# A change to a kernel

A Trainium2 kernel in raw Bass. Each change is traced through the code before it is run; then its result is given, and at the end why.

## The inputs

From the reference program:

~~~python
D_MODEL = 2048
BATCH = 1
SEQ = 256
DEPTH = 1
N_META = 16
CHUNK = 64
HG_CHUNK = 16
LEAD_PAD = CHUNK - N_META
EPS = 1e-6
NEG = -1e30
LB_FLOOR = 1e-30
HG_HEADS = 4
HG_KDIM = 128
HG_VDIM = 128
HG_KEY = HG_HEADS * HG_KDIM
HG_WIDTH = HG_HEADS * HG_VDIM
ML_HEADS = 4
ML_QK = 64
ML_V = 128
ML_QK_W = ML_HEADS * ML_QK
ML_WIDTH = ML_HEADS * ML_V
GATE_CAP = 15.0
SSM_HEADS = 16
SSM_HEADDIM = 64
SSM_WIDTH = SSM_HEADS * SSM_HEADDIM
SSM_STATE = 128
SSM_GROUPS = 4
SSM_BC = SSM_GROUPS * SSM_STATE
CONV_W = 4
CONV_CH = SSM_WIDTH + 2 * SSM_BC
D_MIX = HG_WIDTH + ML_WIDTH + SSM_WIDTH
IN_SPLITS = (HG_KEY, HG_KEY, HG_WIDTH, HG_WIDTH,
             ML_QK_W, ML_QK_W, ML_WIDTH, ML_WIDTH, ML_HEADS, ML_HEADS,
             SSM_WIDTH, CONV_CH, SSM_HEADS)
D_IN = sum(IN_SPLITS)
N_GROUPS_MOE = 4
EXPERTS_PER_GROUP = 8
N_EXPERTS = N_GROUPS_MOE * EXPERTS_PER_GROUP
TOP_K = 2
D_EXPERT = 512
MOE_BLOCK = 128
kernel_name = 'hymba_hgrn2_mlstm_ssd_hmoe'
~~~

The reference program's inputs, by name, type and shape:

~~~text
x: float32 [1, 256, 2048]
meta_tokens: float32 [16, 2048]
hg_lb_logits: float32 [1, 512]
norm_mix_w: float32 [1, 2048]
w_in: float32 [1, 2048, 6680]
hg_norm_w: float32 [1, 512]
ml_b_i: float32 [1, 4]
ml_b_f: float32 [1, 4]
ml_norm_w: float32 [1, 512]
ssm_conv_w: float32 [1, 4, 2048]
ssm_conv_b: float32 [1, 2048]
ssm_dt_bias: float32 [1, 16]
ssm_a_log: float32 [1, 16]
ssm_d: float32 [1, 16]
ssm_norm_w: float32 [1, 1024]
w_out: float32 [1, 2048, 2048]
norm_ffn_w: float32 [1, 2048]
moe_w_group: float32 [1, 2048, 4]
moe_b_group: float32 [1, 4]
moe_w_router: float32 [1, 4, 2048, 8]
moe_b_router: float32 [1, 4, 8]
moe_w1: float32 [1, 32, 2048, 512]
moe_w3: float32 [1, 32, 2048, 512]
moe_w2: float32 [1, 32, 512, 2048]
final_norm_w: float32 [2048]
~~~

## The kernel

This version passes the check below. Parts that the changes do not touch are left out, as marked.

~~~python
import numpy as np
import concourse.bass as bass
from concourse import mybir
from contextlib import ExitStack
class Steps:
    def __init__(self, eng, sem):
        self.eng, self.sem, self.n, self.reg, self.per = eng, sem, 0, None, 0
    def link(self, ins):
        ins.then_inc(self.sem, 1)
        self.n += 1
        self.eng.wait_ge(self.sem, self.n if self.reg is None else self.reg * self.per + self.n)
    def enter(self, reg, per):
        self.reg, self.per, self.before = reg, per, self.n
# ... lines 14 to 17 left out
def hymba_moe_layer(nc, x, meta_tokens, hg_lb_logits, norm_mix_w, w_in, hg_norm_w, ml_b_i, ml_b_f,
# ... lines 19 to 27 left out
    P = 128
    D = x.shape[2]
    NM = meta_tokens.shape[0]
    SEQ = x.shape[1]
    T = NM + SEQ
    KD = D // P
# ... lines 34 to 40 left out
    GRP, EPG = moe_w_router.shape[1], moe_w_router.shape[3]
    NE = GRP * EPG
    FE = moe_w1.shape[3]
    KF = FE // P
    NA = SEQ // P
    CAP = 32
    QR = P // CAP
    NB = SEQ // CAP
    NOV = (2 * SEQ) // (CAP + 1)
    NFB = (NB - 1) * NE
# ... lines 51 to 57 left out
    HQ, HF, HV, HG_, MQ, MK, MV, MO = 24, 28, 32, 36, 40, 42, 44, 48
# ... lines 59 to 67 left out
    PM, PF, PH_, PL, PS, PW, PB = 0, 16, 32, 36, 40, 48, 112
# ... lines 69 to 71 left out
    PW_ = WS0 + WS1 + WD
    ctx = ExitStack()
    with ctx:
        def sb(name, shape, dt=f32):
            return ctx.enter_context(nc.sbuf_tensor(name, shape, dt))
        def sem(name):
            return ctx.enter_context(nc.semaphore(name))
        RING = NSLOT * SLOT
# ... lines 80 to 82 left out
        hT = big[:, RING + KD * T:RING + 2 * KD * T].rearrange("p (k t) -> p k t", t=T)
# ... lines 84 to 90 left out
        MC = P // NM
# ... lines 92 to 124 left out
        ident = sb("ident", [P, P])
        ones = sb("ones", [P, T])
        before = sb("before", [P, P])
        mcaus = sb("mcaus", [P, PW_])
        LV = [1, 2, 4, 8, 16, 32, 64]
        mlev = sb("mlev", [P, len(LV), P])
        par_rows = CBr[:, 0:P]
        lb_rows = CBr[:, P:2 * P]
        epsc = sb("epsc", [P, 1])
        fss = sb("fss", [P, NA, 4])
        frs = sb("frs", [P, NA])
        par = sb("par", [P, P + 4])
# ... lines 137 to 144 stand in the diff
        ss3 = sb("ss3", [P, NA + 1])
        dg = EPb[:, 0:NA * P].rearrange("p (a c) -> p a c", a=NA)
        dgm = EPb[:, NA * P:NA * P + NM]
        sel16 = EPb[:, NA * P + NM:NA * P + 2 * NM]
        gpart = EPb[:, 3 * P:3 * P + T]
        Rb = sb("Rb", [P, T])
        gX = sb("gX", [NFD, T])
        gA = hv[0:NFD, 0, 0:T]
        gZ = sb("gZ", [NFD, T])
        gQ = hv[0:NFD, 1, 0:T]
        gL = hv[0:MLH, 2, 0:T]
        gG = sb("gG", [MLH, T])
        colc = sb("colc", [P, NT, 2 * NFD + MLH])
        pb = [ctx.enter_context(nc.psum_tensor(f"bank{i}", [P, 512], f32)) for i in range(8)]
# ... lines 159 to 161 left out
        E_AT = (2 * SLOT, 4 * SLOT, 0, RING + KD * T)
        def eslot(j):
            return big[:, E_AT[j]:E_AT[j] + ESLOT]
        def part(lo, n):
            return pflat[:, lo:lo + n]
        assert E_AT[3] + ESLOT - RING - 2 * KD * T == 3840
        h2 = big[:, RING:RING + NA * D].rearrange("p (a d) -> p a d", a=NA)
        u2 = part(3840, NA * D).rearrange("p (a d) -> p a d", a=NA)
        xs = part(7936, 512)
        xsT = part(8448, 512).rearrange("p (j g s) -> p j g s", j=4, g=QR)
        hs1 = part(8960, 512)
        ssb = part(9472, KF * CAP)
# ... lines 174 to 180 stand in the diff
        wT = part(13376, NA * P)
        fout = big[:, E_AT[0]:E_AT[0] + NA * D].rearrange("p (a d) -> p a d", a=NA)
        fsq = big[:, E_AT[1]:E_AT[1] + NA * D].rearrange("p (a d) -> p a d", a=NA)
        rat = [9792, 10816]
        def ro(n):
            rat[0] += n
            assert rat[0] <= rat[1]
            return pflat[:, rat[0] - n:rat[0]]
        RK = sb("RK", [P, NA, NE])
        WE = sb("WE", [P, NA, NE])
        io_r = sb("io_r", [P, NB * CAP])
        io_e = sb("io_e", [P, NE])
        io_c = sb("io_c", [P, NFB])
# ... lines 194 to 200 stand in the diff
        ov_e = sb("ov_e", [P, NOV], i32)
        ov_b = sb("ov_b", [P, NOV], i32)
        ov_n = sb("ov_n", [P, 1], i32)
# ... lines 204 to 206 left out
        LWID = [T if h <= 8 or h == 2 * P else 2 * P for h in LH]
        PAR_DMAS = 10
# ... lines 209 to 215 stand in the diff
            "xv_T xv_ev e_ready e_exp sq_ready sum_ready rs_ready ssm_gated hsig hg_gate hlin hln z_gate "
            "hv_T hv_ev lv_d lv_e ml_e ml_exp ml_o ml_abs ml_h mo_gate hg_done "
            "nw_in wr_ready t_ps t_ev u2_ev ss_sq fw_in oh_ready wo_ready xs_ps xs_ev xT_ps xT_ev "
            "h1_ps h3_ps h1_ev h3_ev hT_ps silu_ev hT_ready wt_ev y_ps ys_ev cb_ps y_acc "
            "f_sq f_g f_rs f_act f_sum f_rms ss_sum rms2 "
# ... lines 221 to 224 left out
        X_IN = [sem(f"tokens_in{a}") for a in range(NA)]
        meta_in = sem("meta_in")
# ... lines 227 to 236 stand in the diff
        ohg = ro(NA * GRP).rearrange("p (a c) -> p a c", a=NA)
# ... lines 238 to 250 stand in the diff
            dve.wait_ge(s["lg_ready"], 1)
            for a in range(NA):
# ... lines 253 to 271 stand in the diff
                last = V.max(me_[:, a, :], e8[:, a, :])
            step.link(last)
            for a in range(NA):
                V.max_index(ie[:, a, :], me_[:, a, :], e8[:, a, :])
            V.tensor_tensor(rt_ex[:, :, GRP:GRP + 1], me_[:, :, 1:2], me_[:, :, 0:1], ALU.subtract).then_inc(s["gmax"], 1)
            dve.wait_ge(s["gmax"], 1)
            step.link(V.tensor_copy(ief, ie[:, :, 0:2]))
            step.link(V.scalar_tensor_tensor(ief, bc(igf, [P, NA, 2]), float(EPG), ief, ALU.mult, ALU.add))
            for j in range(2):
                last = V.tensor_tensor(OH[:, :, j, :], io_e[:, 0:NE].unsqueeze(1).to_broadcast([P, NA, NE]),
# ... lines 282 to 293 stand in the diff
            step.link(V.reciprocal(w01[:, :, 0:1], wden))
            step.link(V.tensor_tensor(w01[:, :, 1:2], w01[:, :, 0:1], rt_ex[:, :, GRP:GRP + 1], ALU.mult))
# ... lines 296 to 298 left out
            for a in range(NA):
                last = V.scalar_tensor_tensor(WE[:, a, :], OH[:, a, 1, :], w01[:, a, 1:2], WE[:, a, :],
                                              ALU.mult, ALU.add)
            step.link(last)
        AHEAD = 4
        def further_passes(V, step, i0):
            if i0 == 0:
                for b in range(1, NB):
                    last = V.tensor_scalar(F_[:, (b - 1) * NE:b * NE], cnt[:, :], float(CAP * b), None, ALU.is_gt)
# ... lines 308 to 311 left out
            for i in range(i0, NOV, AHEAD):
                step.link(V.scalar_tensor_tensor(S_, O_, float(i), F_, ALU.is_equal, ALU.mult))
                for q, src in enumerate((io_c, io_b)):
                    step.link(V.scalar_tensor_tensor(Sj, S_, 1.0, src[:, :], ALU.mult, ALU.mult,
                                                     accum_out=ovf[:, q, i:i + 1]))
            if i0 == AHEAD - 1:
                V.tensor_copy(ov_e[:, :], ovf[:, 0, :])
                V.tensor_copy(ov_b[:, :], ovf[:, 1, :]).then_inc(s["ov_ready"], 1)
# ... lines 320 to 331 left out
        def _(sp):
# ... lines 333 to 335 left out
            sp.dma_start(wg[:, :, NFD:NFD + MLH],
                         w_in[0, :, C_IF:C_IF + MLH].rearrange("(k p) c -> p k c", p=P)).then_inc(s["gatew_in"], 16)
            sp.dma_start(wg[:, :, 0:MLH],
                         w_in[0, :, C_IF + MLH:C_Z].rearrange("(k p) c -> p k c", p=P)).then_inc(s["gatew_in"], 16)
            sp.dma_start(wg[:, :, MLH:NFD],
                         w_in[0, :, C_DT:C_DT + SSH].rearrange("(k p) c -> p k c", p=P)).then_inc(s["gatew_in"], 16)
            for c in range(1, (NIN + NOUT) // 2):
                if c == 12:
# ... lines 344 to 350 stand in the diff
                w, col = (w_in, COLS[2 * c]) if 2 * c < NIN else (w_out, P * (2 * c - NIN))
                sp.dma_start(wchunk(c % 2), columns(w, col)).then_inc((s["in_a"], s["in_b"])[c % 2], 16)
# ... lines 353 to 361 left out
            sp.wait_ge(s["t_ps"], 4 * NA)
# ... lines 363 to 378 left out
            sp.wait_ge(s["ov_ready"], 1)
            count = sp.value_load(ov_n[0:1, 0:1], min_val=0, max_val=NOV)
# ... lines 381 to 389 left out
            for a, q, done in ((0, 0, s["f_act"]), (0, 1, s["f_act"]), (1, 1, s["f_done"]), (1, 0, s["f_done"])):
                sp.wait_ge(done, 1 + (q if a == 0 else 1 - q))
                sp.dma_start(out[0, a * P:(a + 1) * P, q * 1024:(q + 1) * 1024],
                             fout[:, a, q * 1024:(q + 1) * 1024]).then_inc(s["out_sem"], 16)
            sp.wait_ge(s["out_sem"], 64)
        @block.gpsimd
        def _(pool):
# ... lines 397 to 400 left out
            V.affine_select(out=ident[:, :], in_=ident[:, :], compare_op=ALU.not_equal, fill=1.0, base=0,
                            pattern=[[-1, P]], channel_multiplier=1).then_inc(s["ident_ready"], 1)
# ... lines 403 to 414 left out
            V.tensor_tensor(sel16, selq[:, 0:NM], selq[:, NM:2 * NM], ALU.add).then_inc(s["selq_ready"], 1)
            step.link(V.memset(wg[:, :, NFD + MLH:32], 0.0))
            V.affine_select(out=before[:, :], in_=before[:, :], compare_op=ALU.is_gt, fill=0.0, base=0,
                            pattern=[[1, P]], channel_multiplier=-1)
            for c, n in ((0, P), (WS0, P), (WS0 + WS1, TL)):
                V.affine_select(out=mcaus[:, c:c + n], in_=mcaus[:, c:c + n], compare_op=ALU.is_ge, fill=0.0,
                                base=0, pattern=[[1, n]], channel_multiplier=-1)
            for li, h in enumerate(LV):
                m = mlev[:, li, :].rearrange("p (b r h) -> p b r h", r=2, h=h)[:, :, 1, :]
                step.link(V.memset(m, 1.0))
                step.link(V.affine_select(out=m, in_=m, compare_op=ALU.is_ge, fill=0.0, base=0,
                                          pattern=[[-2 * h, P // (2 * h)], [0, h]], channel_multiplier=1))
# ... lines 427 to 434 stand in the diff
            V.iota(io_b[:, :], pattern=[[CAP, NB - 1], [0, NE]], base=CAP, channel_multiplier=0,
                   allow_small_or_imprecise_dtypes=True).then_inc(s["iotas"], 1)
# ... lines 437 to 441 left out
            def spread_rows(dst, r0, n):
                return pool.dma_start(dst.rearrange("p r t -> p (r t)"),
                                      rows_d[r0:r0 + n, :].rearrange("r t -> (r t)").partition_broadcast(P))
            for p in range(SSH // 2):
                if p >= 3:
                    pool.wait_ge(s["e_ready"], p - 2)
                spread_rows(ssm_rows[p % 3], 2 * p, 2).then_inc(ssm_rows_in[p % 3], 16)
                if p == 2:
# ... lines 450 to 463 stand in the diff
            for j in range(6):
                a, d = j // 4, j % 4
                pool.wait_ge(s["y_acc"], count * 8 + (8 * (NE - 1) + j + 1))
                V.tensor_tensor(fout[:, a, d * 512:(d + 1) * 512], h2[:, a, d * 512:(d + 1) * 512],
                                fw[:, d * 512:(d + 1) * 512], ALU.mult).then_inc(s["f_g"], 1)
        @block.scalar
        def _(act):
# ... lines 471 to 474 left out
            for c in range(MC):
                act.dma_start(xmeta[NM * c:NM * (c + 1), :],
                              meta_tokens[:, c * (D // MC):(c + 1) * (D // MC)]).then_inc(meta_in, 16)
            par_dmas = [(par_rows[PF:PF + 16, :], norm_ffn_w[0].rearrange("(r c) -> r c", c=P)),
# ... lines 479 to 481 left out
                        (par_rows[PW:PW + 64, :], ssm_conv_w[0].rearrange("j (r c) -> (j r) c", c=P)),
                        (par_rows[PB:PB + 16, :], ssm_conv_b[0].rearrange("(r c) -> r c", c=P)),
# ... lines 484 to 490 stand in the diff
            act.wait_ge(s["params_zeroed"], 1)
            V.activation(spare[:, 0:1], epsc[:, :], ACT.Ln)
            def row_squares(a):
                src = xin[:, a, :] if a < NA else xmeta
                act.wait_ge(X_IN[a] if a < NA else meta_in, 16 if a < NA else 16 * MC)
                junk = big[:, RING + a * D:RING + a * D + (D if a < NA else D // MC)]
                V.activation(junk, src, ACT.Square, accum_out=ss3[:, a:a + 1]).then_inc(s["sums_in"], 1)
            def token_rows(i):
                a, g = i // 4, i % 4
                act.wait_ge(s["v_ev"], i + 1)
                V.activation(hT[:, 4 * g:4 * g + 4, NM + a * P:NM + (a + 1) * P],
                             pb[i % 4][:, :].rearrange("p (k t) -> p k t", k=4), ACT.Copy).then_inc(s["x_ev"], 1)
# ... lines 503 to 516 left out
            V.activation(Rb[:, :], Rb[:, :], ACT.Exp, scale=-0.5).then_inc(s["rms_ready"], 1)
            for dst, src in ((gcols[0:MLH, 0:1], ml_b_f), (gcols[MLH:NFD, 0:1], ssm_dt_bias),
                             (gcols[MLH:NFD, 1:2], ssm_a_log), (gcols[0:MLH, 2:3], ml_b_i)):
                act.dma_start(dst, src[0].rearrange("(r c) -> r c", c=1)).then_inc(s["gate_cols_in"], 16)
# ... lines 521 to 528 left out
            V.activation(gpart, pb[5][:, 0:T], ACT.Copy).then_inc(s["gate_sb"], 1)
# ... lines 530 to 532 left out
            V.activation(gL[:, :], pb[6][IG0:IG0 + MLH, 0:T], ACT.Tanh, scale=1.0 / 15, bias=gcols[0:MLH, 2:3]).then_inc(
                s["li_ready"], 1)
            act.wait_ge(s["fd_x"], 1)
            V.activation(gX[0:MLH, :], gX[0:MLH, :], ACT.Tanh, scale=1.0 / 15).then_inc(s["fd_tanh"], 1)
            act.wait_ge(s["fd_x"], 2)
            step.link(V.activation(gQ[:, :], gX[:, :], ACT.Abs))
            V.activation(gQ[:, :], gQ[:, :], ACT.Exp, scale=-1.0).then_inc(s["fd_e"], 1)
            act.wait_ge(s["em_t"], 1)
            V.activation(gZ[0:MLH, :], gZ[0:MLH, :], ACT.Exp, scale=-1.0).then_inc(s["em_exp"], 1)
# ... lines 542 to 548 left out
            def v_out(c):
                a, n = c % 3, TT[c % 3][1]
                act.wait_ge(s["hv_T"], c + 1)
                V.activation((hv, mv)[c // 3][0:n, a, :], pb[(7, 7, 7, 4, 5, 4)[c]][0:n, :],
                             ACT.Copy).then_inc(s["hv_ev"], 1)
            def x_out(m):
                a, part = m // 2, m % 2
                n = TT[a][1]
                act.wait_ge(s["xv_T"], m + 1)
                V.activation(xv[0:n, a, part * 512:(part + 1) * 512], pb[4 + m % 4][0:n, :],
                             ACT.Copy).then_inc(s["xv_ev"], 1)
# ... lines 560 to 564 left out
            def gate_exp(h):
                act.wait_ge(s["ml_e"], h + 1)
                V.activation(E2[:, h % 2, 0:WS0 + WS1], E2[:, h % 2, 0:WS0 + WS1], ACT.Exp, scale=-1.0)
                V.activation(E2[0:TL, h % 2, WS0 + WS1:PW_], E2[0:TL, h % 2, WS0 + WS1:PW_], ACT.Exp,
                             scale=-1.0).then_inc(s["ml_exp"], 1)
# ... lines 570 to 572 left out
            def squares(made, count, src, sq):
                act.wait_ge(made, count)
                V.activation(sq, src, ACT.Square).then_inc(s["sq_ready"], 1)
            def inverse_rms(no, tiles, rs):
                for g in range(4):
                    act.wait_ge(s["sum_ready"], 4 * no + g + 1)
                    last = V.activation(rs[:, g, :], pb[4 + g][:, 0:T], ACT.Ln, scale=1.0 / (P * tiles),
                                        bias=epsc[:, 0:1])
                step.link(last)
                V.activation(rs[:, :, :], rs[:, :, :], ACT.Exp, scale=-0.5).then_inc(s["rs_ready"], 1)
# ... lines 583 to 586 left out
            V.activation(proj[:, HF:HF + 4, :], proj[:, HF:HF + 4, :], ACT.Sigmoid, scale=-1.0).then_inc(s["hsig"], 1)
# ... lines 588 to 628 left out
            for u in range(40, 48):
# ... lines 630 to 640 left out
                if u == 47:
                    act.wait_ge(s["in_ev"], 4 + 48)
                    V.activation(proj[:, Z0 + 4:Z0 + 8, :], proj[:, Z0 + 4:Z0 + 8, :], ACT.Silu).then_inc(s["z_gate"], 1)
# ... lines 644 to 678 stand in the diff
                             pb[2][:, :].rearrange("t (p k) -> t k p", k=KF), ACT.Copy).then_inc(s["h1_ev"], 1)
            def silu(n):
                act.wait_ge(s["hT_ps"], n + 1)
                V.activation(ssb, pb[4][:, 0:KF * CAP], ACT.Silu).then_inc(s["silu_ev"], 1)
            def rows_y(n):
# ... lines 684 to 711 stand in the diff
            rows_y(count + (NE - 1))
            def square(j):
                a, d = j // 4, j % 4
                act.wait_ge(s["y_acc"], count * 8 + (8 * (NE - 1) + j + 1))
                V.activation(fsq[:, a, d * 512:(d + 1) * 512], h2[:, a, d * 512:(d + 1) * 512], ACT.Square,
                             accum_out=fss[:, a, d:d + 1]).then_inc(s["f_sq"], 1)
            def root(a):
                act.wait_ge(s["f_sum"], a + 1)
                V.activation(frs[:, a:a + 1], frs[:, a:a + 1], ACT.Sqrt, scale=1.0 / D, bias=epsc[:, 0:1]).then_inc(
# ... lines 721 to 729 left out
            for q in range(2):
                V.activation(fout[:, 0, q * 1024:(q + 1) * 1024], fout[:, 0, q * 1024:(q + 1) * 1024], ACT.Copy,
                             scale=frs[:, 0:1]).then_inc(s["f_act"], 1)
        @block.vector
        def _(dve):
# ... lines 735 to 739 left out
            V.tensor_copy(par[:, PM:PM + KD], pb[5][:, 0:KD]).then_inc(s["mix_ev"], 1)
# ... lines 741 to 749 left out
            for h in range(2):
                V.tensor_tensor(vT.rearrange("p (c h) t -> p h c t", h=2)[:, h, :, 0:NM],
                                pb[4][:, h * P:(h + 1) * P].rearrange("p (c t) -> p c t", c=MC),
                                par[:, PM:PM + KD].rearrange("p (c h) -> p h c", h=2)[:, h, :].unsqueeze(2).to_broadcast(
                                    [P, MC, NM]), ALU.mult).then_inc(s["v_ev"], 1)
# ... lines 755 to 760 left out
            V.tensor_copy(par[:, KD:P + 4], pb[7][:, KD:P + 4]).then_inc(s["par_ev"], 1)
            dve.wait_ge(s["par_ev"], 1)
            V.tensor_tensor(lb4[:, 0, :], par[:, P:P + 4], par[:, P:P + 4], ALU.subtract).then_inc(s["lb_diff"], 1)
# ... lines 764 to 786 left out
            V.tensor_scalar(gX[:, :], pb[6][0:NFD, 0:T], gcols[:, 0:1], None, ALU.add).then_inc(s["fd_x"], 1)
# ... lines 788 to 845 left out
            def level_scale(l):
                dve.wait_ge(s["lv_e"], l + 1)
                wl, wr_ = halves(W[l % 2], l)
                kl, _ = halves(proj[:, HF:HF + 4, :], l)
                _, qr = halves(proj[:, HQ:HQ + 4, :], l)
# ... lines 851 to 916 left out
            def gate_scores(h):
# ... lines 918 to 927 left out
                V.tensor_tensor(P2[0:TL, h % 2, WS0 + WS1:PW_], P2[0:TL, h % 2, WS0 + WS1:PW_],
                                mcaus[0:TL, WS0 + WS1:PW_], ALU.mult).then_inc(s["ml_pt"], 1)
# ... lines 930 to 1015 left out
            dve.wait_ge(s["in_ev"], 4 + NIN)
            for h in range(MLH):
# ... lines 1018 to 1024 stand in the diff
                V.tensor_tensor(hT[:, u, NM:T], hT[:, u, NM:T], pb[u % 4][:, 0:SEQ], ALU.add).then_inc(s["in_ev"], 1)
            routing(dve, V, step)
            def tokens_hot(n, e, b):
                for a in range(NA):
                    last = V.tensor_scalar(oh[:, a, :], io_r[:, bass.ds(b, CAP)], RK[:, a, bass.ds(e, 1)],
                                           rs2[:, a:a + 1], ALU.is_equal, ALU.mult)
                last.then_inc(s["oh_ready"], 1)
            def weights_hot(n, e, b):
                for a in range(NA):
                    last = V.tensor_scalar(wo[:, a, :].rearrange("p (g s) -> p g s", g=QR),
                                           io_r[:, bass.ds(b, CAP)].unsqueeze(1).to_broadcast([P, QR, CAP]),
# ... lines 1036 to 1041 stand in the diff
                              pb[3][:, :].rearrange("t (p k) -> t k p", k=KF)).then_inc(s["h3_ev"], 1)
            def gated(n):
                dve.wait_ge(s["silu_ev"], n + 1)
                V.tensor_tensor(hTb, ssb, pb[4][:, KF * CAP:2 * KF * CAP], ALU.mult).then_inc(s["hT_ready"], 1)
            def sums(n, first=False, part=range(8), banks=SUM_BANKS):
                if not first and part[0] == 0:
                    dve.wait_ge(s["y_acc"], n * 8)
                for j in part:
                    a, d = j // 4, j % 4
                    dve.wait_ge(s["cb_ps"], n * 8 + (j + 1))
                    V.tensor_tensor(h2[:, a, d * 512:(d + 1) * 512], h2[:, a, d * 512:(d + 1) * 512],
                                    pb[banks[j]][:, :], ALU.add).then_inc(s["y_acc"], 1)
            def spread_out(n):
                V.tensor_copy(wT, pb[4][:, 2 * KF * CAP:2 * KF * CAP + NA * P]).then_inc(s["wt_ev"], 1)
            tokens_hot(0, 0, 0)
            weights(dve, V, step)
# ... lines 1058 to 1077 stand in the diff
            for n in range(1, AHEAD):
                hidden3(n)
# ... lines 1080 to 1085 stand in the diff
                further_passes(V, step, n)
            with dve.Fori(AHEAD, NE - 3) as i:
# ... lines 1088 to 1093 stand in the diff
            hidden3(NE - 2)
            gated(NE - 2)
            sums(NE - 3)
            spread_out(NE - 2)
            dve.wait_ge(s["ov_ready"], 1)
            count = dve.value_load(ov_n[0:1, 0:1], min_val=0, max_val=NOV)
            sums(NE - 2)
            with dve.If(count > 0):
                with dve.Fori(0, count) as i:
                    e = dve.value_load(ov_e[0:1, bass.ds(i, 1)], min_val=0, max_val=NE - 1)
# ... lines 1104 to 1109 stand in the diff
                    sums(i + (NE - 1))
# ... lines 1111 to 1116 stand in the diff
            def mean(a):
                dve.wait_ge(s["f_sq"], 4 * a + 4)
                V.tensor_reduce(frs[:, a:a + 1], fss[:, a, :], AX.X, ALU.add).then_inc(s["f_sum"], 1)
# ... lines 1120 to 1122 left out
            sums(last, part=range(6), banks=LAST_BANKS)
            mean(0)
            sums(last, part=range(6, 8), banks=LAST_BANKS)
# ... lines 1126 to 1129 left out
            dve.wait_ge(s["y_acc"], count * 8 + 8 * NE)
            dve.wait_ge(s["fw_in"], 16)
            V.scalar_tensor_tensor(fout[:, 1, 1024:2048], h2[:, 1, 1024:2048], frs[:, 1:2], fw[:, 1024:2048],
                                   ALU.mult, ALU.mult).then_inc(s["f_done"], 1)
            dve.wait_ge(s["f_g"], 6)
            V.tensor_scalar(fout[:, 1, 0:1024], fout[:, 1, 0:1024], frs[:, 1:2], None, ALU.mult).then_inc(s["f_done"], 1)
        @block.tensor
        def _(pe):
            V = nc.tensor
            def product(outs, pairs, start=True, stop=True):
                n = len(pairs)
                for j, (a, b) in enumerate(pairs):
                    last = V.matmul(outs, a, b, start=start and j == 0, stop=stop and j == n - 1)
                return last
            pe.wait_ge(s["ident_ready"], 1)
            pe.wait_ge(s["mix_in"], 16)
            V.transpose(pb[5][:, 0:KD], par_rows[0:KD, :], ident[0:KD, 0:KD]).then_inc(s["mix_T"], 1)
# ... lines 1147 to 1167 left out
            V.transpose(pb[7][:, P:P + 4], lb_rows[0:4, :], ident[0:4, 0:4]).then_inc(s["par_T"], 1)
            def tile(u):
# ... lines 1170 to 1181 left out
                product(pb[u % 4][:, f:T], [(wchunk(c % 2)[:, k, u % 2 * P:(u % 2 + 1) * P], src[:, k, f:T])
                                            for k in range(KD)]).then_inc(s["in_tile"], 1)
# ... lines 1184 to 1281 left out
            for u in range(3):
                tile(u)
                if u == 1:
                    pe.wait_ge(s["uT_ready"], 1)
                    pe.wait_ge(s["gatew_in"], 48)
# ... lines 1287 to 1371 left out
            def by_rows(k):
                pe.wait_ge(s["in_ev"], 4 + NIN + k + 1)
# ... lines 1374 to 1383 stand in the diff
                if k == KD - 1:
                    last.then_inc(s["lg_ready"], 1)
# ... lines 1386 to 1401 left out
                by_rows(u - NIN - 1)
            by_rows(NOUT - 1)
# ... lines 1404 to 1412 stand in the diff
                    for g in range(QR):
                        last = V.matmul(pb[0][CAP * g:CAP * (g + 1), :], oh[:, a, :], u2[:, a, g * 512:(g + 1) * 512],
                                        start=a == 0, stop=a == NA - 1)
                last.then_inc(s["xs_ps"], 1)
            def turn_tokens(n):
                pe.wait_ge(s["xs_ev"], n + 1)
                for j in range(4):
                    last = V.transpose(pb[0][:, j * P:(j + 1) * P], xs[:, j * P:(j + 1) * P], ident[:, :])
                last.then_inc(s["xT_ps"], 1)
            def up(n, slots, counts, settled=None):
                pe.wait_ge(s["xT_ev"], n + 1)
# ... lines 1424 to 1446 left out
            def down(n, slot_, count, second=None):
                pe.wait_ge(s["hT_ready"], n + 1)
                pe.wait_ge(m_in[slot_], count)
# ... lines 1450 to 1457 left out
            def combine(n, first=False, banks=SUM_BANKS):
# ... lines 1459 to 1462 left out
                for j in range(8):
# ... lines 1464 to 1466 left out
                    V.matmul(pb[banks[j]][:, :], wT[CAP * g:CAP * (g + 1), a * P:(a + 1) * P],
                             ysb[CAP * g:CAP * (g + 1), :], start=True, stop=True).then_inc(s["cb_ps"], 1)
            def places(e):
                return [((3 * e + r) % 4, 16 * ((3 * e + r) // 4 + 1)) for r in range(3)]
            def one(n, at, ahead=True, before=True, settled=None, second=None, first=False):
# ... lines 1472 to 1475 left out
                if ahead:
                    turn_tokens(n + 1)
# ... lines 1478 to 1484 stand in the diff
            up(1, [places(1)[0][0], places(1)[1][0]], [places(1)[0][1], places(1)[1][1]])
            tokens(2)
# ... lines 1487 to 1497 left out
            pe.wait_ge(s["ov_ready"], 1)
            count = pe.value_load(ov_n[0:1, 0:1], min_val=0, max_val=NOV)
# ... lines 1500 to 1538 left out
~~~

## The check

Each version is built for the chip and then run in the instruction-level simulator with its race detector on. The run must end, and the outputs must be finite and agree with the reference within bounds. A version can fail by a data race, a semaphore race, a deadlock, NaN or inf, wrong values, a read of memory that it has not written, or a refusal by the build. The simulator fills memory that was never written with NaN and refuses most reads of bytes that still belong to an earlier tile.

## Change 1, to the kernel above

~~~diff
--- before.py
+++ after.py
@@ -137,8 +137,9 @@
         lb4 = sb("lb4", [P, 4, 4])
         wg = sb("wg", [P, KD, 32])
         gsel = sb("gsel", [P, IG0 + MLH])
-        wr = sb("wr", [P, KD, 36])
-        brow = sb("brow", [P, 36])
+        wr = sb("wr", [P, KD, 40])
+        brow = sb("brow", [P, 40])
+        nwc = sb("nwc", [P, KD])
         dB = sb("dB", [P, SSH])
         dcol = sb("dcol", [P, SSH // 2])
         gcols = sb("gcols", [NFD, 4])
@@ -174,7 +175,6 @@
         hTb = part(9600, KF * CAP)
         hs3 = part(9792, 512)
         ysb = part(10304, 512)
-        nwrow = part(10880, D)
         fw = part(10880, D)
         oh = part(13056, NA * CAP).rearrange("p (a s) -> p a s", a=NA)
         wo = part(13120, NA * P).rearrange("p (a c) -> p a c", a=NA)
@@ -194,7 +194,7 @@
         io_b = sb("io_b", [P, NFB])
         selq = sb("selq", [P, CAP])
         cnt = sb("cnt", [P, NE])
-        ss2 = sb("ss2", [P, NA, 4])
+        ss2 = sb("ss2", [P, NA, 5])
         rs2 = sb("rs2", [P, NA])
         ssum = sb("ssum", [P, NA])
         spare = sb("spare", [P, 2])
@@ -209,7 +209,7 @@
         HEADS_AT = [[e for e in range(SSH) if 3 + e * 12 // SSH == u] for u in range(16)]
         LEVELS_AT = [[-1, 0], [1, 2], [3, 4], [5, 6], [7, 8]]
         s = {n: sem(n) for n in (
-            "rs2 iotas gmax pairs ranks gmax_e ov_ready gatew_in f_done out_sem "
+            "rs2 iotas counted t3_ps gmax pairs ranks gmax_e ov_ready gatew_in f_done out_sem "
             "par_in routerw_in in_a in_b in_ev pool_steps "
             "ident_ready consts act_steps conv_done params_zeroed rms_ready gate_cols_in lb_diff lb_exp "
             "alog_exp gf_ready gcols_ready li_ready fd_x fd_tanh fd_e em_t em_exp in_tile conv_acc "
@@ -227,10 +227,11 @@
         ssm_rows_in = [sem(f"ssm_rows_in{j}") for j in range(3)]
         m_in = [sem(f"expert_in{j}") for j in range(4)]
         half_in = sem("second_half_in")
-        LG = GRP + NE
+        GW = 8
+        LG = GW + NE
         L = ro(NA * LG).rearrange("p (a c) -> p a c", a=NA)
         rt_ex = ro(NA * 5).rearrange("p (a c) -> p a c", a=NA)
-        g8, e8, mg, me_ = (ro(NA * 8).rearrange("p (a c) -> p a c", a=NA) for _ in range(4))
+        e8, mg, me_ = (ro(NA * 8).rearrange("p (a c) -> p a c", a=NA) for _ in range(3))
         ig, ie = (ro(NA * 8).bitcast(u32).rearrange("p (a c) -> p a c", a=NA) for _ in range(2))
         igf, gsum, wden = (ro(NA).rearrange("p (a c) -> p a c", a=NA) for _ in range(3))
         ief, w01 = (ro(NA * 2).rearrange("p (a c) -> p a c", a=NA) for _ in range(2))
@@ -238,13 +239,14 @@
         esel = ro(NA * NE).rearrange("p (a g e) -> p a g e", a=NA, g=GRP)
         OH = ro(NA * 2 * NE).rearrange("p (a j e) -> p a j e", a=NA, j=2)
         chosen = ro(NA * NE).rearrange("p (a e) -> p a e", a=NA)
-        F_, O_, S_, Sj = (part(10880 + i * NFB, NFB) for i in range(4))
-        ovf = part(10880 + 4 * NFB, 2 * NOV).rearrange("p (a c) -> p a c", a=2)
+        old = mlev[:, :, :].rearrange("p l c -> p (l c)")
+        F_, O_, S_, Sj = (old[:, i * NFB:(i + 1) * NFB] for i in range(4))
+        ovf = mcaus[:, 0:2 * NOV].rearrange("p (a c) -> p a c", a=2)
         def routing(dve, V, step):
             def bc(ap, shape):
                 return ap.to_broadcast(shape)
-            V.memset(g8, -3e38)
-            dve.wait_ge(s["ss_sq"], 4 * NA)
+            dve.wait_ge(s["iotas"], 1)
+            dve.wait_ge(s["ss_sq"], 5 * NA)
             V.tensor_reduce(ssum[:, :].unsqueeze(2), ss2[:, :, :], AX.X, ALU.add).then_inc(s["ss_sum"], 1)
             dve.wait_ge(s["rms2"], 1)
             step.link(V.reciprocal(rs2[:, :], rs2[:, :]))
@@ -253,19 +255,17 @@
                 last = V.scalar_tensor_tensor(L[:, a, :], pb[(4, 7)[a]][:, 0:LG], rs2[:, a:a + 1],
                                               brow[:, :], ALU.mult, ALU.add)
             step.link(last)
-            step.link(V.tensor_copy(g8[:, :, 0:GRP], L[:, :, 0:GRP]))
             for a in range(NA):
-                last = V.max(mg[:, a, :], g8[:, a, :])
+                last = V.max(mg[:, a, :], L[:, a, 0:GW])
             step.link(last)
             for a in range(NA):
-                last = V.max_index(ig[:, a, :], mg[:, a, :], g8[:, a, :])
+                last = V.max_index(ig[:, a, :], mg[:, a, :], L[:, a, 0:GW])
             step.link(last)
             step.link(V.tensor_copy(igf, ig[:, :, 0:1]))
             V.tensor_tensor(rt_ex[:, :, 0:GRP], L[:, :, 0:GRP], bc(mg[:, :, 0:1], [P, NA, GRP]), ALU.subtract)
-            dve.wait_ge(s["iotas"], 1)
             step.link(V.tensor_tensor(ohg, io_e[:, 0:GRP].unsqueeze(1).to_broadcast([P, NA, GRP]),
                                       bc(igf, [P, NA, GRP]), ALU.is_equal))
-            step.link(V.tensor_tensor(esel, L[:, :, GRP:LG].rearrange("p a (g e) -> p a g e", g=GRP),
+            step.link(V.tensor_tensor(esel, L[:, :, GW:LG].rearrange("p a (g e) -> p a g e", g=GRP),
                                       ohg.unsqueeze(3).to_broadcast([P, NA, GRP, EPG]), ALU.mult))
             step.link(V.tensor_reduce(e8, esel.rearrange("p a g e -> p a e g"), AX.X, ALU.add))
             for a in range(NA):
@@ -282,12 +282,12 @@
                                        bc(ief[:, :, j:j + 1], [P, NA, NE]), ALU.is_equal)
             step.link(last)
             V.tensor_tensor(chosen, OH[:, :, 0, :], OH[:, :, 1, :], ALU.add).then_inc(s["pairs"], 1)
-            dve.wait_ge(s["ranks"], 1)
+            dve.wait_ge(s["ranks"], NA)
             step.link(V.scalar_tensor_tensor(RK[:, :, :], pb[7][:, 0:NA * NE].rearrange("p (a e) -> p a e", a=NA), 1.0,
                                              chosen, ALU.add, ALU.mult))
-            step.link(V.tensor_scalar(RK[:, :, :], RK[:, :, :], -1.0, None, ALU.add))
         def weights(dve, V, step):
-            step.link(V.tensor_copy(cnt[:, :], pb[7][:, NA * NE:(NA + 1) * NE]))
+            dve.wait_ge(s["counted"], 1)
+            step.link(V.tensor_copy(cnt[:, :], pb[1][:, 0:NE]))
             dve.wait_ge(s["gmax_e"], 1)
             step.link(V.tensor_reduce(gsum, rt_ex[:, :, 0:GRP], AX.X, ALU.add))
             step.link(V.scalar_tensor_tensor(wden, rt_ex[:, :, GRP:GRP + 1], 1.0, gsum, ALU.add, ALU.mult))
@@ -344,7 +344,7 @@
                     sp.dma_start(wr[:, :, 0:GRP],
                                  moe_w_group[0].rearrange("(k p) g -> p k g", p=P)).then_inc(s["routerw_in"], 16)
                     for g in range(GRP):
-                        sp.dma_start(wr[:, :, GRP + g * EPG:GRP + (g + 1) * EPG],
+                        sp.dma_start(wr[:, :, GW + g * EPG:GW + (g + 1) * EPG],
                                      moe_w_router[0, g].rearrange("(k p) e -> p k e", p=P)).then_inc(s["routerw_in"], 16)
                 if c >= 2:
                     sp.wait_ge(s["in_tile"], 2 * c - 2)
@@ -427,8 +427,10 @@
                 last = V.affine_select(out=m, in_=m, compare_op=ALU.is_ge, fill=0.0, base=h - 1,
                                        pattern=[[2 * h, P // (2 * h)], [0, h]], channel_multiplier=-1)
             last.then_inc(s["consts"], 1)
+            V.memset(wr[:, :, GRP:GW], 0.0)
+            V.memset(brow[:, GRP:GW], -3e38)
             V.iota(io_e[:, :], pattern=[[1, NE]], base=0, channel_multiplier=0, allow_small_or_imprecise_dtypes=True)
-            V.iota(io_r[:, :], pattern=[[1, NB * CAP]], base=0, channel_multiplier=0,
+            V.iota(io_r[:, :], pattern=[[1, NB * CAP]], base=1, channel_multiplier=0,
                    allow_small_or_imprecise_dtypes=True)
             V.iota(io_c[:, :], pattern=[[0, NB - 1], [1, NE]], base=0, channel_multiplier=0,
                    allow_small_or_imprecise_dtypes=True)
@@ -450,14 +452,6 @@
                     spread_rows(gate_rows, SSH, MLH).then_inc(s["gate_rows_in"], 16)
             pool.wait_ge(s["e_ready"], SSH // 2)
             spread_rows(floor_rows, SSH + MLH, MLH).then_inc(s["floor_rows_in"], 16)
-            pool.wait_ge(s["nw_in"], 16)
-            for g in range(4):
-                for a in range(NA):
-                    pool.wait_ge(s["t_ev"], NA * g + a + 1)
-                    V.tensor_tensor(u2[:, a, :].rearrange("t (c p) -> t c p", p=P)[:, :, 32 * g:32 * (g + 1)],
-                                    h2[:, a, g * 512:(g + 1) * 512].rearrange("t (q c) -> t c q", c=16),
-                                    nwrow[:, g * 512:(g + 1) * 512].rearrange("t (q c) -> t c q", c=16),
-                                    ALU.mult).then_inc(s["u2_ev"], 1)
             pool.wait_ge(s["ov_ready"], 1)
             count = pool.value_load(ov_n[0:1, 0:1], min_val=0, max_val=NOV)
             pool.wait_ge(s["fw_in"], 16)
@@ -484,7 +478,7 @@
                         (lb_rows[0:4, :], hg_lb_logits[0].rearrange("(r c) -> r c", c=P)),
                         (dB[:, :], ssm_d[0].partition_broadcast(P)),
                         (brow[:, 0:GRP], moe_b_group[0].partition_broadcast(P)),
-                        (brow[:, GRP:GRP + NE], moe_b_router[0].rearrange("g e -> (g e)").partition_broadcast(P))]
+                        (brow[:, GW:LG], moe_b_router[0].rearrange("g e -> (g e)").partition_broadcast(P))]
             for dst, src in par_dmas:
                 act.dma_start(dst, src).then_inc(s["par_in"], 16)
             assert len(par_dmas) == PAR_DMAS
@@ -644,35 +638,43 @@
                     den_abs(3)
             tile_out(48, ACT.Sigmoid)
             squares(s["ml_h"], MLH, mlo, sqH)
-            act.dma_start(nwrow, norm_ffn_w[0].partition_broadcast(P)).then_inc(s["nw_in"], 16)
+            act.dma_start(fw, final_norm_w.partition_broadcast(P)).then_inc(s["fw_in"], 16)
+            act.dma_start(nwc[:, :], norm_ffn_w[0].rearrange("(p c) -> p c", c=KD)).then_inc(s["nw_in"], 16)
             tile_out(49, ACT.Sigmoid)
             squares(s["ssm_gated"], 1, proj[:, Z0:Z0 + 8, :], sq8)
             inverse_rms(1, 1, rs4)
             tile_out(50, ACT.Sigmoid)
             inverse_rms(2, 2, rs4z)
             tile_out(51, ACT.Sigmoid)
+            def token_squares(a, rows, sums_to, junk):
+                V.activation(junk, rows, ACT.Square, accum_out=sums_to).then_inc(s["ss_sq"], 1)
+            def token_copies(a, rows, k0, n):
+                V.activation(u2[:, a, :].rearrange("t (c p) -> t c p", p=P)[:, :, 8 * k0:8 * (k0 + n)],
+                             rows.rearrange("t (q c) -> t c q", c=KD), ACT.Copy).then_inc(s["u2_ev"], 1)
+                V.activation(h2[:, a, k0 * P:(k0 + n) * P], rows, ACT.Copy).then_inc(s["t_ev"], 1)
             for g in range(4):
+                n = 4 if g < 3 else 3
                 if g:
                     act.wait_ge(s["ss_sq"], NA * g)
-                if g == 3:
-                    V.activation(spare[:, 0:1], epsc[:, :], ACT.Sqrt)
                 for a in range(NA):
-                    act.wait_ge(s["t_ps"], NA * g + a + 1)
-                    V.activation((xs, hs1)[a], pb[5 + a][:, :], ACT.Square,
-                                 accum_out=ss2[:, a, g:g + 1]).then_inc(s["ss_sq"], 1)
-                if g == 3:
-                    act.wait_ge(s["ss_sum"], 1)
-                    V.activation(rs2[:, :], ssum[:, :], ACT.Sqrt, scale=1.0 / D, bias=epsc[:, 0:1]).then_inc(s["rms2"], 1)
+                    act.wait_ge(s["t_ps"] if g < 3 else s["t3_ps"], (NA * g if g < 3 else 0) + a + 1)
+                    token_squares(a, pb[5 + a][:, 0:n * P], ss2[:, a, g:g + 1], (xs, hs1)[a][:, 0:n * P])
                 for a in range(NA):
-                    V.activation(h2[:, a, g * 512:(g + 1) * 512], pb[5 + a][:, :], ACT.Copy).then_inc(s["t_ev"], 1)
+                    token_copies(a, pb[5 + a][:, 0:n * P], 4 * g, n)
+            V.activation(spare[:, 0:1], epsc[:, :], ACT.Sqrt)
+            act.wait_ge(s["ss_sq"], 4 * NA)
+            for a in range(NA):
+                act.wait_ge(s["t_ps"], 3 * NA + a + 1)
+                token_squares(a, pb[0][:, a * P:(a + 1) * P], ss2[:, a, 4:5], (xs, hs1)[a][:, 0:P])
+            act.wait_ge(s["ss_sum"], 1)
+            V.activation(rs2[:, :], ssum[:, :], ACT.Sqrt, scale=1.0 / D, bias=epsc[:, 0:1]).then_inc(s["rms2"], 1)
+            for a in range(NA):
+                token_copies(a, pb[0][:, a * P:(a + 1) * P], KD - 1, 1)
             act.wait_ge(s["gmax"], 1)
             V.activation(rt_ex, rt_ex, ACT.Exp).then_inc(s["gmax_e"], 1)
             def tokens_out(n):
                 act.wait_ge(s["xs_ps"], n + 1)
                 V.activation(xs, pb[0][:, :], ACT.Copy).then_inc(s["xs_ev"], 1)
-            def turned_out(n):
-                act.wait_ge(s["xT_ps"], n + 1)
-                V.activation(xsT.rearrange("p j g s -> p (j g s)"), pb[0][:, :], ACT.Copy).then_inc(s["xT_ev"], 1)
             def hidden1(n):
                 act.wait_ge(s["h1_ps"], n + 1)
                 V.activation(hs1.rearrange("t (k p) -> t k p", p=P),
@@ -684,28 +686,23 @@
                 act.wait_ge(s["y_ps"], n + 1)
                 V.activation(ysb, pb[5][:, :], ACT.Copy).then_inc(s["ys_ev"], 1)
             tokens_out(0)
-            turned_out(0)
             with act.Fori(0, NE - 2) as i:
                 hidden1(i)
                 tokens_out(i + 1)
                 silu(i)
-                turned_out(i + 1)
                 rows_y(i)
             hidden1(NE - 2)
             silu(NE - 2)
             act.wait_ge(s["ov_ready"], 1)
-            act.dma_start(fw, final_norm_w.partition_broadcast(P)).then_inc(s["fw_in"], 16)
             count = act.value_load(ov_n[0:1, 0:1], min_val=0, max_val=NOV)
             rows_y(NE - 2)
             with act.If(count > 0):
                 with act.Fori(0, count) as i:
                     tokens_out(i + (NE - 1))
-                    turned_out(i + (NE - 1))
                     hidden1(i + (NE - 1))
                     silu(i + (NE - 1))
                     rows_y(i + (NE - 1))
             tokens_out(count + (NE - 1))
-            turned_out(count + (NE - 1))
             hidden1(count + (NE - 1))
             silu(count + (NE - 1))
             V.activation(spare[:, 1:2], epsc[:, :], ACT.Sqrt)
@@ -1018,7 +1015,8 @@
                 last = V.tensor_tensor(proj[:, MO + h, :], proj[:, MO + h, :], mlo[:, h, :], ALU.mult)
             last.then_inc(s["norm_done"], 1)
             dve.wait_ge(s["routerw_in"], 80)
-            V.tensor_tensor(wr[:, :, :], wr[:, :, :], par[:, PF:PF + KD].unsqueeze(2).to_broadcast([P, KD, 36]),
+            dve.wait_ge(s["iotas"], 1)
+            V.tensor_tensor(wr[:, :, :], wr[:, :, :], par[:, PF:PF + KD].unsqueeze(2).to_broadcast([P, KD, LG]),
                             ALU.mult).then_inc(s["wr_ready"], 1)
             for u in range(NOUT):
                 dve.wait_ge(s["in_tile"], NIN + u + 1)
@@ -1036,6 +1034,11 @@
                                            RK[:, a, bass.ds(e, 1)], WE[:, a, bass.ds(e, 1)],
                                            ALU.is_equal, ALU.mult)
                 last.then_inc(s["wo_ready"], 1)
+            def turned_out(n):
+                dve.wait_ge(s["xT_ps"], n + 1)
+                V.tensor_tensor(xsT, pb[0][:, :].rearrange("p (j g s) -> p j g s", j=4, g=QR),
+                                nwc[:, :].rearrange("p (g j) -> p j g", g=QR).unsqueeze(3).to_broadcast(
+                                    [P, 4, QR, CAP]), ALU.mult).then_inc(s["xT_ev"], 1)
             def hidden3(n):
                 dve.wait_ge(s["h3_ps"], n + 1)
                 V.tensor_copy(hs3.rearrange("t (k p) -> t k p", p=P),
@@ -1058,20 +1061,24 @@
             weights_hot(0, 0, 0)
             dve.wait_ge(s["xs_ps"], 1)
             tokens_hot(1, 1, 0)
+            dve.wait_ge(s["nw_in"], 16)
+            turned_out(0)
             def expert(n, first=False):
                 hidden3(n)
                 dve.wait_ge(s["xs_ps"], n + 2)
                 tokens_hot(n + 2, n + 2, 0)
                 gated(n)
+                turned_out(n + 1)
                 if not first:
                     sums(n - 1)
                 spread_out(n)
                 weights_hot(n + 1, n + 1, 0)
-            dve.wait_ge(s["t_ev"], 4 * NA)
+            dve.wait_ge(s["t_ev"], 5 * NA)
             hidden3(0)
             dve.wait_ge(s["xs_ps"], 2)
             tokens_hot(2, 2, 0)
             gated(0)
+            turned_out(1)
             spread_out(0)
             weights_hot(1, 1, 0)
             further_passes(V, step, 0)
@@ -1080,6 +1087,7 @@
                 dve.wait_ge(s["xs_ps"], n + 2)
                 tokens_hot(n + 2, n + 2, 0)
                 gated(n)
+                turned_out(n + 1)
                 sums(n - 1, n == 1)
                 spread_out(n)
                 weights_hot(n + 1, n + 1, 0)
@@ -1088,6 +1096,7 @@
                 expert(i)
             hidden3(NE - 3)
             gated(NE - 3)
+            turned_out(NE - 2)
             sums(NE - 4)
             spread_out(NE - 3)
             weights_hot(NE - 2, NE - 2, 0)
@@ -1104,6 +1113,7 @@
                     b = dve.value_load(ov_b[0:1, bass.ds(i, 1)], min_val=0, max_val=CAP * (NB - 1))
                     tokens_hot(i + (NE - 1), e, b)
                     weights_hot(i + (NE - 1), e, b)
+                    turned_out(i + (NE - 1))
                     hidden3(i + (NE - 1))
                     gated(i + (NE - 1))
                     spread_out(i + (NE - 1))
@@ -1111,6 +1121,7 @@
             last = count + (NE - 1)
             tokens_hot(last, NE - 1, 0)
             weights_hot(last, NE - 1, 0)
+            turned_out(last)
             hidden3(last)
             gated(last)
             spread_out(last)
@@ -1374,10 +1385,12 @@
                 if k % 4 == 0 and k:
                     pe.wait_ge(s["t_ev"], NA * (k // 4))
                 for a in range(NA):
-                    last = V.transpose(pb[5 + a][:, (k % 4) * P:(k % 4 + 1) * P],
-                                       hT[:, k, NM + a * P:NM + (a + 1) * P], ident[:, :])
+                    dst = pb[0][:, a * P:(a + 1) * P] if k == KD - 1 else pb[5 + a][:, (k % 4) * P:(k % 4 + 1) * P]
+                    last = V.transpose(dst, hT[:, k, NM + a * P:NM + (a + 1) * P], ident[:, :])
                     if k % 4 == 3:
                         last.then_inc(s["t_ps"], 1)
+                    if k == KD - 2:
+                        last.then_inc(s["t3_ps"], 1)
                 for a in range(NA):
                     last = V.matmul(pb[(4, 7)[a]][:, 0:LG], hT[:, k, NM + a * P:NM + (a + 1) * P], wr[:, k, :],
                                     start=k == 0, stop=k == KD - 1)
@@ -1404,9 +1417,9 @@
             pe.wait_ge(s["pairs"], 1)
             for a in range(NA):
                 product(pb[7][:, a * NE:(a + 1) * NE],
-                        [(ones[:, 0:P], chosen[:, j, :]) for j in range(a)] + [(before[:, :], chosen[:, a, :])])
-            product(pb[7][:, NA * NE:(NA + 1) * NE],
-                    [(ones[:, 0:P], chosen[:, a, :]) for a in range(NA)]).then_inc(s["ranks"], 1)
+                        [(ones[:, 0:P], chosen[:, j, :]) for j in range(a)] + [(before[:, :], chosen[:, a, :])]
+                        ).then_inc(s["ranks"], 1)
+            product(pb[1][:, 0:NE], [(ones[:, 0:P], chosen[:, a, :]) for a in range(NA)]).then_inc(s["counted"], 1)
             def tokens(n):
                 pe.wait_ge(s["oh_ready"], n + 1)
                 for a in range(NA):
@@ -1478,7 +1491,8 @@
                 if before:
                     combine(n - 1)
                 down(n, *at[2], second)
-            pe.wait_ge(s["u2_ev"], 4 * NA)
+            pe.wait_ge(s["u2_ev"], 5 * NA)
+            pe.wait_ge(s["t_ev"], 5 * NA)
             tokens(0)
             turn_tokens(0)
             one(0, places(0), before=False, second=16, first=True)
~~~

### Trace

1. Hunks in order.
- `wr`, `brow` widen 36→40; new `nwc` [128,16]; `nwrow` goes; `ss2` [P,2,5]; semaphores `counted`, `t3_ps`.
- GW=8, LG=40; `g8` goes; `F_,O_,S_,Sj` move onto `mlev`, `ovf` onto `mcaus`.
- routing: `iotas` wait moves up, `ss_sq` 10, max on `L[:, a, 0:8]`, `esel` from columns 8:40.
- `ranks` wait 2; the −1 on `RK` goes; `cnt` comes from `pb[1]` after `counted`.
- SP: router weights land in `wr` columns 8:40.
- Pool: memsets of `wr`/`brow` columns 4:8; `io_r` base 1; `u2` block removed.
- ACT: `brow[:, 8:40]` load; early `fw` and `nwc` loads; squares and copies in five rounds; `turned_out` removed.
- DVE: `iotas` wait before the `wr` scale; `turned_out` with `nwc`; `t_ev` 10.
- PE: k=15 transposes into `pb[0]`; `t3_ps`; per-a `ranks`; count into `pb[1]`; waits `u2_ev`, `t_ev` 10.

2. Routing scratch. `ro` in elements: L 80, rt_ex 10, e8/mg/me_ 48, ig/ie 32, 6, 8, ohg 8, esel 64, OH 128, chosen 64 = 448, under 1024. NFB = 7·32 = 224; 4·224 = 896 = 7·128, exactly `mlev`. NOV = 512//33 = 15, so `ovf` takes 30 columns of `mcaus`, whose first block alone is 128 wide. Both masks are dead once `norm_done` and the out projection precede routing.

3. Padding columns. Who writes `wr[:, :, 4:8]` and `brow[:, 4:8]`? The Pool memsets; the DMAs write 0:4 and 8:40, disjoint. The memsets carry no increment; they stand before the `io_b` iota with `.then_inc(s["iotas"], 1)`, and DVE now waits `iotas` before scaling `wr`. The Trainium skill, page "GPSIMD Engine Reference", states that each Q7 core works through its own 16 partitions instruction after instruction and that completion needs all eight cores. So the iota's increment follows each core's share of both memsets. Logits in 4:8 are 0·rs2 + (−3e38), finite, never the maximum; `rt_ex` and `esel` skip those columns.

4. Rank values. Before: (rank+1)·chosen − 1 against `io_r` = 0,1,…. Now (rank+1)·chosen against 1,2,…; unchosen tokens give 0, matching nothing. Same selection. `ranks` reaches 2 only after both products, so DVE reads `pb[7]` with no later PE write in that bank nearby.

5. `pb[1]`. PE writes columns 0:32 after `pairs`; DVE's earlier residual read of `pb[1]` (u=13) incremented `in_ev`, which `by_rows` waits on. `weights` waits `counted` before the copy. A later PE write to `pb[1]` sits in `up`, `down` or `combine`, all behind `xT_ev` or `hT_ready`. DVE now increments `xT_ev` after `weights`, whose `step.link` waited for the copy.

6. Transpose counts. `t_ps`: k=3,7,11 give 6, k=15 gives 7, 8; SP's `wait_ge(s["t_ps"], 4 * NA)` still holds. `t3_ps` gets 1, 2 at k=14. k=14 has k%4=2, so no instruction carries two increments. ACT g=3 waits `t3_ps` 1, 2 and reads 384 columns (k=12..14). For a=0 PE is then writing `pb[6]` or `pb[4]`/`pb[7]`, other banks than `pb[5]`. PE's `t_ev` waits at k=4,8,12 need 2,4,6, given by g=0,1,2. Totals: `ss_sq`, `u2_ev`, `t_ev` each 8+2 = 10, matching 5·NA.

7. Is `pb[0]` free for the k=15 transposes? Its last reader is DVE's residual add at u=12 (`pb[u % 4]`), which increments `in_ev`; `by_rows(15)` waits `in_ev` ≥ 4+NIN+16. Free.

8. The fifth round on `pb[0]`. PE issues two transposes into one bank:
- a=0: `pb[0][:, 0:128]`, `t_ps` → 7.
- a=1: `pb[0][:, 128:256]`, `t_ps` → 8.
ACT runs `act.wait_ge(s["t_ps"], 3 * NA + a + 1)` then `token_squares(a, pb[0][:, a * P:(a + 1) * P], …)`. For a=0 the wait is 7, so the Square reads bank 0, all 128 partitions, once only the first transpose has completed. Does an earlier ACT wait cover the second transpose? `act.wait_ge(s["ss_sq"], 4 * NA)` counts ACT's own squares; `t3_ps` ≥ 2 is raised at k=14, before `by_rows(15)`. Does PE hold the second transpose back until the read ends? Nothing stands between the two transposes: the `t_ev` wait of `by_rows` stands before the loop over a, which holds no wait. The Trainium skill, page "PSUM — Partial Sum Buffer", states that a TensorE write and a ScalarE read in one bank × quadrant collide even on disjoint columns, and that guards go by bank. In the old code a=0 and a=1 lay in banks 5 and 6, so a wait per a was enough; here both share bank 0. ACT's read of columns 0:128 and PE's write of columns 128:256 are unordered: a bank conflict.

9. Junk and sums. The g rounds reuse `xs`/`hs1` behind `ss_sq` ≥ 2g; the last round behind 8. `ss2[:, a, 0:5]` is fully written before DVE's wait of 10. `ss_sum` needs 10 squares, all issued before ACT waits on it, so no cycle.

10. `u2` layout. Old: feature f = 16q+c of block g goes to column c·128 + 32g + q, so p = f//16, c = f%16. New: p range 8·k0 … 8·(k0+n), with q counting n·8 values; g=3 covers 96:120, the last round 120:128. Complete. After `tokens` and `turn_tokens`, `xsT[p, j, g, s]` holds column g·512 + j·128 + p, so c = 4g+j. `nwc[p, c]` = w[16p+c], viewed `p (g j) -> p j g`. The weight matches feature f.

11. `turned_out` on DVE. One PSUM input, one SBUF broadcast input, four dims: legal; `nw_in` ≥ 16 is waited first. PE's next `tokens` write to `pb[0]` follows `up`'s `xT_ev` wait. `xsT` is rewritten after `xT_ps` n+2, raised after `up(n)` in PE order. DVE order `gated(n)`, `turned_out(n+1)`, `sums(n-1)`: PE's `turn_tokens(n + 1)` precedes `combine(n - 1)` in `one`, so no cycle there; the rest of `one` and the tail loops are left out.

12. Removed Pool waits (`nw_in`, `t_ev`). The `nw_in` wait moved to DVE; `u2` no longer reads `h2`. PE's `tokens(0)` overwrites `pb[0]` only after `u2_ev` and `t_ev` reach 10. `fw` loads at the point and address where `nwrow` loaded, and `F_`…`ovf` no longer overlay it. Which readers `u2`'s bytes had earlier is in lines left out; `t_ps` follows the whole out projection's start.

13. Weighing. Values, counts and layouts agree. The one fault found is step 8: the wait on `t_ps` = 7 leaves the a=1 transpose unordered against ACT's read of the same bank on every schedule, since no semaphore joins them. It comes before the expert loop. It involves disjoint bytes, so the report depends on bank-level detection; the forecast is a data race, a PSUM bank conflict on `pb[0]`.

Verdict before the run: it fails with a data race (chance of passing: 27 in 100).

### Result

The version failed with a data race.

~~~text
PsumBankConflict: PSUM bank conflict (core 0): Activation READ(bank0) and the earlier PE WRITE(bank0) both use PSUM bank 0, partitions 0-31, and nothing orders them: the earlier instruction is PE instruction #1484 and engine Activation is only synchronized with PE instructions through #1483.
Prior Instruction I-3926 :  PE Matmult out=[dt.float32@bank0_set+128:[[512, 128], [1, 128]]] in=[dt.float32@ident_set:[[128, 128], [1, 128]], dt.float32@big_set+33152:[[47424, 128], [1, 128]]] start_tensor_calc=True stop_tensor_calc=True is_transpose=True tile_size=(128, 128) tile_position=(0, 0)  update:S[t_ps]++1
Current Instruction I-811 : ACT Activation wait:S[t_ps]>=7 out=[dt.float32@big_set+41216:[[47424, 128], [1, 128]], dt.float32@ss2_set+4:[[10, 128], [1, 1]]] in=[dt.float32@bank0_set:[[512, 128], [1, 128]], 0, 1, 0] func=ActivationFunctionType.Square  update:S[ss_sq]++1
~~~

## Trying a fix

Step 8 found this fault: the Square waiting `S[t_ps]>=7` reads `bank0_set` and is synchronized through PE #1483, while the a=1 transpose, PE #1484, writes `bank0_set+128` unordered. Both fifth-round reads must wait for both transposes, so for `t_ps` 8.

~~~diff
--- before.py
+++ after.py
@@ -665,5 +665,5 @@
             act.wait_ge(s["ss_sq"], 4 * NA)
             for a in range(NA):
-                act.wait_ge(s["t_ps"], 3 * NA + a + 1)
+                act.wait_ge(s["t_ps"], 4 * NA)
                 token_squares(a, pb[0][:, a * P:(a + 1) * P], ss2[:, a, 4:5], (xs, hs1)[a][:, 0:P])
             act.wait_ge(s["ss_sum"], 1)
~~~

The count of 8 comes with the second transpose, so no ACT read of `pb[0]` can start before both writes end; the copies follow in ACT order. PE needs nothing from ACT between the two transposes, so no cycle arises. Earlier rounds use separate banks, 5 and 6. The remaining risk is a second fault that this one hid, in the expert loop or in left-out lines around the moved buffers. Chance of passing: 83 in 100.

The patched version passed the check.

The run confirms that the message's pair is now ordered and that no second fault shows in the simulator; the patched version was not run on a chip. The patch cures the fault: only the a=0 Square's wait changes, from 7 to 8. It gives up that Square's overlap with the a=1 transpose, which one shared bank forbids. A second bank for a=1 would also remove the conflict, but that bank's other uses would then have to be ordered too: `pb[1]`, for one, takes the count product.

## Why change 1 failed

The rule is in the Trainium skill, page "PSUM — Partial Sum Buffer": two engines in one bank × quadrant collide even on disjoint columns, so guards go by bank × quadrant, or more simply by bank. Before the change the same per-tile wait was safe because each tile had its own bank, `pb[5 + a]`.

A chip would be harmed whenever the two overlap: that page reports a `PSUM_COLLISION` error and wrong read data; not run on a chip.

The trace in hindsight. Step 8 decided it, with the right pair, bank and wait value (7 where 8 was needed). The sums recount: 448, 896, 30, and 10 for `ss_sq`, `u2_ev` and `t_ev`.

Several closures rested on left-out lines: step 2 (masks dead before routing), step 4 (no later `pb[7]` write nearby), step 5 (where `pb[1]` is next written), step 11 (PE order inside `one`) and step 12 (earlier users of `u2`). The patched version keeps the lines of all five and passes, which settles them for the simulator only. Step 13's doubt is settled: the detector reports disjoint columns, naming the bank and partitions 0-31.

To carry over. When a change packs PE outputs that had separate PSUM banks into one bank, check that each reader on another engine is ordered against every PE write to the same bank and 32-partition quadrant, not only the write of its own columns: either its wait covers the write, or PE waits for the reader before it writes.
